# A change to a kernel

A Trainium2 kernel in raw Bass. Each change is traced through the code before it is run; then its result is given, and at the end why.

## The inputs

From the reference program:

~~~python
D_MODEL = 1024
BATCH = 1
SEQ = 256
DEPTH = 2
GRID_W = 64
CTX_LEN = 256
HEAD_DIM = 64
ROPE_THETA = 10000.0
NORM_EPS = 1e-6
NEG_INF = -1e30
SWA_HEADS = 8
SWA_KV_HEADS = 2
WINDOW = 128
BLOCK = 128
RWKV_HEADS = 8
RWKV_WIDTH = RWKV_HEADS * HEAD_DIM
DECAY_LORA = 64
AAA_LORA = 64
GATE_LORA = 128
RWKV_GN_EPS = 64e-5
DIFF_HEADS = 4
DIFF_V_DIM = 2 * HEAD_DIM
DIFF_SUBLN_EPS = 1e-5
N_BRANCHES = 3
D_FF = 2816
N_EXPERTS = 8
TOP_K = 2
D_FF_EXPERT = 3584
MOE_BLOCK = 128
N_DENSE = (DEPTH + 1) // 2
N_MOE = DEPTH // 2
SWA_Q = SWA_HEADS * HEAD_DIM
SWA_KV = SWA_KV_HEADS * HEAD_DIM
RWKV_SPLITS = (RWKV_WIDTH, RWKV_WIDTH, RWKV_WIDTH, DECAY_LORA, DECAY_LORA, AAA_LORA, AAA_LORA, GATE_LORA)
RWKV_COLS = 3 * RWKV_WIDTH + 2 * DECAY_LORA + 2 * AAA_LORA + GATE_LORA
DIFF_QK = DIFF_HEADS * 2 * HEAD_DIM
DIFF_V = DIFF_HEADS * DIFF_V_DIM
IN_SPLITS = (SWA_Q, SWA_KV, SWA_KV, RWKV_COLS, DIFF_QK, DIFF_QK, DIFF_V, N_BRANCHES * D_MODEL)
~~~

The reference program's inputs, by name, type and shape:

~~~text
x: float32 [1, 256, 1024]
c: float32 [1, 1024]
ctx: float32 [1, 256, 1024]
c_ctx: float32 [1024]
ada_w: float32 [2, 1024, 6144]
ada_b: float32 [2, 6144]
pre_mix_g: float32 [2, 1024]
post_mix_g: float32 [2, 1024]
pre_ffn_g: float32 [2, 1024]
post_ffn_g: float32 [2, 1024]
w_in: float32 [2, 1024, 7296]
swa_sink: float32 [2, 8]
rwkv_mu_prev: float32 [2, 1920]
rwkv_mu_next: float32 [2, 1920]
rwkv_w0: float32 [2, 2, 512]
rwkv_w_up: float32 [2, 2, 64, 512]
rwkv_a0: float32 [2, 2, 512]
rwkv_a_up: float32 [2, 2, 64, 512]
rwkv_g_up: float32 [2, 128, 512]
rwkv_k_k: float32 [2, 512]
rwkv_k_a: float32 [2, 512]
rwkv_r_k: float32 [2, 8, 64]
rwkv_lnx_g: float32 [2, 512]
rwkv_lnx_b: float32 [2, 512]
diff_lambda: float32 [2, 4, 64]
diff_subln_g: float32 [2, 128]
proj_swa: float32 [2, 512, 1024]
proj_rwkv: float32 [2, 512, 1024]
proj_diff: float32 [2, 512, 1024]
w_out: float32 [2, 1024, 1024]
ffn_w_gate: float32 [1, 1024, 2816]
ffn_w_up: float32 [1, 1024, 2816]
ffn_w_down: float32 [1, 2816, 1024]
router_w: float32 [1, 1024, 8]
moe_w_gate: float32 [1, 8, 1024, 3584]
moe_w_up: float32 [1, 8, 1024, 3584]
moe_w_down: float32 [1, 8, 3584, 1024]
~~~

## The kernel

This version passes the check below. Parts that the changes do not touch are left out, as marked.

~~~python
import math
from contextlib import ExitStack
import numpy as np
import concourse.bass as bass
from concourse import mybir
D = 1024
T = 512
SEQ = 256
KT = D // 128
HD = 64
CH = 64
NCH = T // CH
# ... lines 13 to 22 left out
KAPPA = math.exp(-0.5)
BWD = [3, 2, 1, 0, 7, 6, 5, 4]
# ... lines 25 to 33 left out
def tables():
# ... lines 35 to 40 left out
    for p in range(128):
        q = p % 64
        axis, half, i = q // 32, (q % 32) // 16, q % 16
# ... lines 44 to 50 left out
    eye = np.eye(128, dtype=f)
# ... lines 52 to 57 left out
    masks = [two(lambda d: later[d](c, r)), two(lambda d: later[d](c, r) | (c == r))]
# ... lines 59 to 62 left out
    masks = np.stack(masks, 1).reshape(128, -1)
# ... lines 64 to 68 left out
for _n, _w in [("eye", 128), ("perm", 128), ("swap", 128), ("blk", 128), ("ones", 128), ("cos", 256), ("sin", 256),
               ("band", 256), ("masks", 10 * 128), ("iota", 128),
# ... lines 71 to 74 left out
M_STRICT_T, M_INCL_T, M_LEVEL, M_PAIR_T, M_EYE = 0, 1, 2, 8, 9
class Ring:
    def __init__(self, banks, full, free):
        self.banks, self.full, self.free = banks, full, free
        self.made = self.taken = self.due = 0
        self.jobs = {}
    def claim(self):
        self.due = max(0, self.made - len(self.banks) + 1)
        return self.banks[self.made % len(self.banks)]
    def done(self, name=None):
        self.made += 1
        self.jobs[name] = self.made
    def take(self):
        self.taken += 1
        return self.banks[(self.taken - 1) % len(self.banks)]
# ... lines 90 to 109 left out
    def __call__(self, sem, k=1):
        self.n[sem.name] = self.n.get(sem.name, 0) + k
        return self.n[sem.name]
def trunk(nc, io, out, dbg=None, stop=None):
# ... lines 114 to 119 left out
    with ctx:
        def sb(name, shape, dt=f32):
            return ctx.enter_context(nc.sbuf_tensor(name, shape, dt))
        def sem(name):
            return ctx.enter_context(nc.semaphore(name))
        HT = sb("HT", [128, KT, T])
        AT = sb("AT", [128, KT, T])
        SLOTS, SLOT = 3, 4096
        WR = sb("WR", [128, SLOTS, SLOT])
        YA = sb("YA", [128, 4, T])
        YB = sb("YB", [128, 4, T])
        YC = sb("YC", [128, 4, T])
        tab = sb("tab", [128, TAB_W])
        vec = sb("vec", [128, 2 * VEC_L + 16])
        rep = sb("rep", [128, 2, 8 + 256])
        mods = sb("mods", [128, 48, 2])
        coef = sb("coef", [128, 4, KT, 2])
        silc = sb("silc", [128, KT, 2])
        muc = sb("muc", [128, RT_TILES])
        cvec = sb("cvec", [128, 32])
# ... lines 140 to 146 stand in the diff
        AR_W = 21100
        ar = sb("ar", [128, AR_W])
        def V(l, name, i=None):
            a, w = VEC[name]
            a += l * VEC_L
            return vec[:, a:a + w] if i is None else vec[:, a + i:a + i + 1]
# ... lines 153 to 155 left out
        eye, perm, swap, blk, ones = tb("eye"), tb("perm"), tb("swap"), tb("blk"), tb("ones")
        masks = tb("masks").rearrange("p (m d c) -> p m d c", m=10, d=2)
        def area(at, n, w=T):
            return ar[:, at:at + n * w].rearrange("p (n w) -> p n w", n=n)
        Rr, Rk, Rv, Rkk = area(0, 4), area(2048, 4), area(4096, 4), area(6144, 4)
        Ra = ar[:, 8192:12288].rearrange("p (d j t) -> p d j t", d=2, j=4)
        CW = CH + 1
# ... lines 163 to 181 stand in the diff
        Kd = area(5120, 4)
        Vt = area(7168, 4, 640)
        Pb = ar[:, 9728:9728 + 2048].rearrange("p (i c t) -> p i c t", i=2, c=2)
# ... lines 185 to 206 left out
        banks = [ctx.enter_context(nc.psum_tensor(f"bank{i}", [128, 512], f32))[:, :] for i in range(8)]
        A = Ring(banks[0:3], sem("a_full"), sem("a_free"))
        V_ = Ring(banks[3:6], sem("v_full"), sem("v_free"))
        S = Ring(banks[6:8], sem("s_full"), sem("s_free"))
        A2 = Ring(banks[0:3], sem("a2_full"), sem("a2_free"))
        V2 = Ring(banks[3:6], sem("v2_full"), sem("v2_free"))
        S2 = Ring(banks[6:8], sem("s2_full"), sem("s2_free"))
        flag_ready = sem("flag_ready")
        dve_step2 = sem("dve_step2")
        down_step = [sem("down_step_0"), sem("down_step_1")]
        w_in = [sem(f"weights_in_{i}") for i in range(SLOTS)]
        consts_in = sem("consts_in")
# ... lines 219 to 224 stand in the diff
        h_ready = sem("h_ready")
        sq_ready = sem("sq_ready")
        at_scaled = sem("at_scaled")
        at_ready = sem("at_ready")
        dve_step = sem("dve_step")
        act_step = sem("act_step")
        to_pe_a = sem("act_to_pe")
        to_pe_v = sem("vector_to_pe")
        to_act = sem("vector_to_act")
        to_dve = sem("act_to_vector")
        lam_in, lam_out = sem("exponent_ready"), sem("exponential_ready")
        to_pool = sem("vector_to_pool")
        p_ready = sem("p_ready")
        m_ready = sem("m_ready")
        es_ready = sem("es_ready")
# ... lines 240 to 242 left out
        def chunk(*parts):
            at, res = 0, []
# ... lines 245 to 250 left out
        for l in range(2):
# ... lines 252 to 275 left out
            else:
                chunk(kxn(io["router_w"][0], slice(0, NE)))
                first_moe = len(chunks)
                for e in range(NE):
# ... lines 280 to 282 left out
                    for j in range(ET // 4):
                        rows = slice(512 * j, 512 * j + 512)
                        chunk(kxn(io["moe_w_down"][0, e, rows, :], slice(0, D)))
        W = Stream(chunks, w_in, WR)
        W2 = Stream(chunks[first_moe:], [sem(f"overflow_weights_in_{i}") for i in range(SLOTS)], WR)
# ... lines 288 to 290 left out
        hq = [(q, h) for q in range(8) for h in range(2)]
        def pair(x, q, h):
            return x[64 * h:64 * h + 64, 64 * q:64 * q + 64]
# ... lines 294 to 299 stand in the diff
            if stop is not None and name == stop:
                done[0] = True
# ... lines 302 to 307 stand in the diff
        def _(pe):
            seen = Seen()
            pe.wait_ge(consts_in, 64)
            def mm(o, lhsT, rhs, first, last):
                return pe.matmul(o, lhsT, rhs, start=first, stop=last)
            def ada(l):
                if l == 0:
                    pe.wait_ge(silc_ready, seen(silc_ready))
                jobs = []
                def turn(j):
                    pe.wait_ge(A.free, jobs[j])
                    bank = V_.claim()
                    pe.wait_ge(V_.free, V_.due)
# ... lines 321 to 356 left out
            def recurrence_inputs(l):
# ... lines 358 to 385 left out
                for j in range(4):
                    bank = A.claim()
                    pe.wait_ge(A.free, A.due)
# ... lines 389 to 392 left out
                for j in range(4):
                    pe.wait_ge(to_pe_v, seen(to_pe_v))
                    bank = A.claim()
                    pe.wait_ge(A.free, A.due)
                    last = mm(bank, blk, tmpT[j % 2], True, True)
                    last.then_inc(A.full, 1)
                    A.done(("kknorm", l, j))
                for j in range(4):
                    pe.wait_ge(to_pe_v, seen(to_pe_v))
                    bank = V_.claim()
                    pe.wait_ge(V_.free, V_.due)
# ... lines 404 to 478 stand in the diff
                    for j in range(4):
                        pe.wait_ge(to_pe_v, seen(to_pe_v))
                        ring = V_ if what == "mean" else A
                        bank = ring.claim()
                        pe.wait_ge(ring.free, ring.due)
                        src = YA[:, j, c0:T] if what == "mean" else tmpO[j % 2][:, c0:T]
                        last = mm(bank[:, c0:T], blk, src, True, True)
                        last.then_inc(ring.full, 1)
                        ring.done(("gn" + what, l, j))
            def rope(l, tiles):
                for n, x in enumerate(tiles):
                    bank = V_.claim()
                    pe.wait_ge(V_.free, V_.due)
                    last = mm(bank[:, 0:SEQ], perm, x[:, SEQ:T], True, True)
                    last.then_inc(V_.full, 1)
                    V_.done(("rope", l, n))
# ... lines 495 to 500 stand in the diff
                pe.wait_ge(*landed())
                w = w8(arrive(), 256)
                feature_major(w, 1, 0, A, ("ks", l))
                bank = V_.claim()
                pe.wait_ge(V_.free, V_.due)
                for b in range(4):
                    for k in range(KT):
                        last = mm(bank[:, 128 * b:128 * b + 128], AT[:, k, 128 * b:128 * b + 128], w[:, k, 128:256],
# ... lines 509 to 538 left out
            def attention(l):
                its = items(l)
                def scores(n):
                    kind, u, qb = its[n]
# ... lines 543 to 553 left out
                def turn(n):
                    kind, u, qb = its[n]
# ... lines 556 to 562 left out
                def values(n):
                    kind, u, qb = its[n]
# ... lines 565 to 706 left out
            def experts(p, A, V_, S, W):
# ... lines 708 to 738 left out
                for e in range(NE):
# ... lines 740 to 761 left out
                    for h in range(2):
                        ys.append(S.banks[(S.made + h) % 2])
                        pe.wait_ge(S.free, max(0, S.made + h - 1))
                    for j in range(ET // 4):
                        pe.wait_ge(*W.landed())
                        w = W.arrive().rearrange("p (k n) -> p k n", k=4)
                        for k in range(4):
                            f_ = 4 * j + k
                            for h in range(2):
                                last = mm(ys[h], hidm[:, f_, :], w[:, k, 512 * h:512 * h + 512], f_ == 0, f_ == ET - 1)
                                if f_ == ET - 1:
                                    last.then_inc(S.full, 1)
# ... lines 774 to 777 left out
                        else:
                            W.release(S)
                combine(NE - 1)
            for l in range(2):
                if stage(f"ada{l}"):
                    ada(l)
                    norm(0)
                if stage(f"rwin{l}"):
                    recurrence_inputs(l)
                if stage(f"rwstep{l}"):
                    for i in range(NCH):
                        recurrence_step(l, i)
                    recurrence_output(l)
                if stage(f"attn{l}"):
                    attention_inputs(l)
                    attention(l)
                if stage(f"merge{l}"):
                    merge(l)
                if stage(f"ffn{l}"):
                    norm(C0s[l])
                    (ffn if l == 0 else moe)(l)
        done[0] = False
        marks.clear()
        @block.scalar
        def _(act):
# ... lines 803 to 806 left out
            def a(ins, s, wait=False):
                own[s.name] = own.get(s.name, 0) + 1
                ins.then_inc(s, 1)
                if wait:
                    act.wait_ge(s, own[s.name])
            def f(out, in_, func, **k):
                return act.activation(out, in_, func, **k)
            def free(ins, name=None):
                ins.then_inc(A.free, 1)
                if name is not None:
                    marks[name] = A.taken
# ... lines 818 to 829 left out
            def norm(l, c0, which):
# ... lines 831 to 837 left out
                for k in range(KT):
                    for s in range(c0 // SEQ, 2):
                        act.wait_ge(at_scaled, seen(at_scaled))
                        ins = f(AT[:, k, SEQ * s:SEQ * s + SEQ], AT[:, k, SEQ * s:SEQ * s + SEQ], ACT.Identity,
                                bias=mods[:, (0 if which == "mix" else 24) + k, s:s + 1])
                    a(ins, at_ready)
            def recurrence_inputs(l):
# ... lines 845 to 848 left out
                for d in range(2):
                    for j in range(4):
# ... lines 851 to 853 left out
                        if n >= 2:
                            act.wait_ge(to_act, seen(to_act))
# ... lines 856 to 862 left out
                act.wait_ge(V_.free, V_.jobs[(("rw", l, 3), 2)])
                a(f(sgd, gdin, ACT.Sigmoid), to_pe_a)
                for j in range(4):
                    bank = A.take()
                    act.wait_ge(A.full, A.taken)
                    free(f(YB[:, j, :], bank[:, :], ACT.Copy), ("g", l, j))
                act.wait_ge(to_act, seen(to_act, 2))
                for j in range(4):
                    bank = A.take()
                    act.wait_ge(A.full, A.taken)
                    if j:
# ... lines 874 to 909 stand in the diff
                    bank = A.take()
                    act.wait_ge(A.full, A.taken)
                    if j:
                        act.wait_ge(to_act, seen(to_act))
                    free(f(RS[:, 0, c0:T], bank[:, c0:T], ACT.Sqrt, bias=cvec[:, 1:2]), ("gnroot", l, j))
                act.wait_ge(to_act, seen(to_act))
# ... lines 916 to 927 left out
            def attention(l):
                its = items(l)
                for n in range(len(its) + 1):
                    if n < len(its):
                        kind, u, qb = its[n]
# ... lines 933 to 945 left out
                    if n >= 1:
                        kind, u, qb = its[n - 1]
# ... lines 948 to 1006 left out
            def experts(p, A, V_, S):
                for e in range(NE):
                    for j in range(ET // 2):
# ... lines 1010 to 1012 left out
                        if m >= 0:
                            act.wait_ge(V_.free, V_.jobs[("hid", p, m // (ET // 2), m % (ET // 2))])
                        f(htm[:, j % 2, :], bank[:, 0:2 * CAP], ACT.Silu).then_inc(A.free, 1)
                        marks[("silu", p, e, j)] = A.taken
                    if e:
                        act.wait_ge(V_.full, V_.jobs[("combine", p, e - 1)])
                    for h in range(2):
                        bank = S.take()
                        act.wait_ge(S.full, S.taken)
                        f(Ysb[:, 512 * h:512 * h + 512], bank[:, :], ACT.Copy).then_inc(S.free, 1)
            for l in range(2):
# ... lines 1024 to 1028 left out
                if stage(f"rwstep{l}"):
                    for i in range(NCH):
                        recurrence_step(l, i)
                    recurrence_output(l)
                if stage(f"attn{l}"):
                    attention_inputs(l)
                    attention(l)
                if stage(f"merge{l}"):
                    merge(l)
                if stage(f"ffn{l}"):
                    norm(l, C0s[l], "ffn")
                    (ffn if l == 0 else moe)(l)
            if done[0]:
                f(cvec[:, 30:31], cvec[:, 0:1], ACT.Copy).then_inc(act_step, 1)
        done[0] = False
        @block.vector
        def _(dve):
# ... lines 1046 to 1048 left out
            def v(ins, s=None, wait=True):
                s = s or chain[0]
                own[s.name] = own.get(s.name, 0) + 1
                ins.then_inc(s, 1)
                if wait:
                    dve.wait_ge(s, own[s.name])
            def vf(ins, wait=True):
                ins.then_inc(V_.free, 1)
                if wait:
                    dve.wait_ge(V_.free, V_.taken)
            TT, TS, STT = dve.tensor_tensor, dve.tensor_scalar, dve.scalar_tensor_tensor
# ... lines 1060 to 1077 left out
            def norm(l, c0, which):
# ... lines 1079 to 1081 left out
                for k in range(KT):
                    for s in range(c0 // SEQ, 2):
                        c = slice(SEQ * s, SEQ * s + SEQ)
                        v(STT(AT[:, k, c], HT[:, k, c], coef[:, ci, k, s:s + 1], RS[:, 1, c], ALU.mult, ALU.mult),
                          at_scaled, wait=False)
            def recurrence_inputs(l):
# ... lines 1088 to 1108 left out
                for n in range(8):
# ... lines 1110 to 1112 left out
                    for c in range(NCH):
# ... lines 1114 to 1118 left out
                        ins = dve.tensor_tensor_scan(o, onesw, i_, 0.0, ALU.mult, ALU.add)
# ... lines 1120 to 1123 left out
                for j in range(4):
                    v(TS(Rkk[:, j, :], Rk[:, j, :], V(l, "k_k", j), None, ALU.mult))
                    if j >= 2:
                        dve.wait_ge(A.full, A.jobs[("kknorm", l, j - 2)])
                    v(TT(tmpT[j % 2], Rkk[:, j, :], Rkk[:, j, :], ALU.mult), to_pe_v)
                for j in range(4):
                    dve.wait_ge(A.free, marks[("kkroot", l, j)])
# ... lines 1131 to 1133 left out
                dve.wait_ge(A.free, marks[("rate", l, 7)])
                v(TS(cv2, V(l, "k_a"), -2.0, 2.0, ALU.mult, ALU.add))
                def bonus_in(j):
# ... lines 1137 to 1139 left out
                    v(TT(t, t, Rk[:, j, :], ALU.mult))
                    v(STT(t, t, V(l, "r_k", j), Rr[:, j, :], ALU.mult, ALU.mult), to_pe_v)
                def bonus_out(j):
                    bank = V_.take()
                    dve.wait_ge(V_.full, V_.taken)
                    vf(STT(YC[:, j, :], bank[:, :], 64.0, Rv[:, j, :], ALU.mult, ALU.mult))
                for j in range(5):
                    if j < 4:
# ... lines 1148 to 1227 stand in the diff
                for j in range(4):
                    bank = V_.take()
                    dve.wait_ge(V_.full, V_.taken)
                    vf(TT(YA[:, j, c0:T], YA[:, j, c0:T], bank[:, c0:T], ALU.subtract))
                for j in range(4):
                    if j >= 2:
                        dve.wait_ge(A.full, A.jobs[("gnvar", l, j - 2)])
                    v(TT(tmpO[j % 2][:, c0:T], YA[:, j, c0:T], YA[:, j, c0:T], ALU.mult), to_pe_v)
                dve.wait_ge(A.free, marks[("g", l, 3)])
                for j in range(4):
                    y = YA[:, j, c0:T]
                    dve.wait_ge(A.free, marks[("gnroot", l, j)])
# ... lines 1240 to 1244 left out
            def attention_inputs(l):
                bank = V_.take()
                dve.wait_ge(V_.full, V_.taken)
                vf(dve.tensor_copy(Vt[:, :, 0:128], bank[:, :].rearrange("p (b n) -> p b n", b=4)), wait=False)
# ... lines 1249 to 1252 left out
                cs, sn = tb("cos"), tb("sin")
# ... lines 1254 to 1265 left out
            def attention(l):
# ... lines 1267 to 1269 left out
                def maxima(n):
                    kind, u, qb = its[n]
# ... lines 1272 to 1285 left out
                def normalise(n):
                    kind, u, qb = its[n]
# ... lines 1288 to 1301 left out
                def empty(n):
                    kind, u, qb = its[n]
# ... lines 1304 to 1306 left out
                    if kind == "s":
                        h = u % 2
                        ins = dve.tensor_copy(YA[64 * h:64 * h + 64, u // 2, qc], bank[64 * h:64 * h + 64, 0:128])
                    else:
                        ins = dve.tensor_copy(YC[:, u, qc], bank[:, 0:128])
# ... lines 1312 to 1322 left out
                for j in range(4):
                    dve.wait_ge(A.free, marks[("dfroot", l, j)])
                    v(dve.reciprocal(RS[:, 1, c0:T], RS[:, 0, c0:T]), to_act)
                    ins = STT(YC[:, j, c0:T], YC[:, j, c0:T], cvec[:, 7:8], RS[:, 1, c0:T], ALU.mult, ALU.mult)
# ... lines 1327 to 1401 left out
            def experts(p, A, V_):
                def take():
                    return V_.take()
# ... lines 1405 to 1408 left out
                def select(e):
                    for b in range(2):
                        r = rt[:, b, :]
                        ins = TS(Psel[:, e % 2, b, :], tb("iota"), r[:, 56 + e:57 + e], r[:, 48 + e:49 + e],
# ... lines 1413 to 1437 left out
                for e in range(NE):
                    if e < NE - 1:
                        select(e + 1)
                    for j in range(ET // 2):
                        dve.wait_ge(A.free, marks[("silu", p, e, j)])
# ... lines 1443 to 1457 left out
            for l in range(2):
                if stage(f"ada{l}"):
                    ada(l)
                    norm(l, 0, "mix")
                if stage(f"rwin{l}"):
                    recurrence_inputs(l)
                if stage(f"rwstep{l}"):
                    for i in range(NCH):
                        recurrence_step(l, i)
                    recurrence_output(l)
                if stage(f"attn{l}"):
                    attention_inputs(l)
# ... lines 1470 to 1475 left out
            v(dve.memset(cvec[:, 3:4], 0.0), to_pool)
            pool_n[0] = own[to_pool.name]
        @block.gpsimd
        def _(pool):
            pool.dma_start(tab[:, :], io["tables"]).then_inc(consts_in, 16)
            pool.dma_start(vec[:, :], io["vectors"]).then_inc(consts_in, 16)
# ... lines 1482 to 1496 stand in the diff
                pool.wait_ge(act_step, 1)
                env = dict(HT=HT, AT=AT, YA=YA, YB=YB, YC=YC, ar=ar, mods=mods, coef=coef, cvec=cvec)
                for name, dst in (dbg or {}).items():
                    pool.dma_start(dst, env[name][:, :, :]).then_inc(stored, 16)
                pool.wait_ge(stored, 16 * len(dbg or {}))
# ... lines 1502 to 1552 left out
~~~

## The check

Each version is built for the chip and then run in the instruction-level simulator with its race detector on. The run must end, and the outputs must be finite and agree with the reference within bounds. A version can fail by a data race, a semaphore race, a deadlock, NaN or inf, wrong values, a read of memory that it has not written, or a refusal by the build. The simulator fills memory that was never written with NaN and refuses most reads of bytes that still belong to an earlier tile.

## Change 1, to the kernel above

~~~diff
--- before.py
+++ after.py
@@ -140,7 +140,7 @@
         sink8, cv2 = cvec[:, 8:16], cvec[:, 16:20]
         st = sb("st", [128, 4, 2, 4])
         RS = sb("RS", [128, 2, T])
-        eS = sb("eS", [128, 2, 8])
+        eS = sb("eS", [128, 2, 2, 8])
         rt = sb("rt", [128, 2, 64])
         rti = sb("rti", [128, 2, 8], u32)
         flag = sb("flag", [1, 1], mybir.dt.int32)
@@ -163,19 +163,23 @@
         Rc = ar[:, 12288:12288 + 2 * 4 * NCH * CW].rearrange("p (d j c w) -> p d j c w", d=2, j=4, c=NCH)
         TR0 = 12288 + 2 * 4 * NCH * CW
         HTf = HT[:, :, :].rearrange("p k t -> p (k t)")
-        names = ["E1", "E2", "E3", "ba", "ka", "LT", "X", "XT"]
+        ATf = AT[:, :, :].rearrange("p k t -> p (k t)")
+        names = ["E10", "E20", "E30", "ba0", "ka0", "LT", "X", "XT"]
         tr = {n: HTf[:, i * 512:i * 512 + 512] for i, n in enumerate(names)}
-        names = ["MT", "RBT", "RKT", "bt", "kt", "at", "vt", "S"]
+        names = ["E11", "E21", "E31", "ba1", "ka1", "G", "U"]
+        tr.update({n: ATf[:, i * 512:i * 512 + 512] for i, n in enumerate(names)})
+        names = ["MT", "RBT", "RKT", "bt", "kt", "sq", "vt", "S"]
         tr.update({n: ar[:, TR0 + i * 512:TR0 + i * 512 + 512] for i, n in enumerate(names)})
-        tr.update({"T1": RS[:, 0, :], "Sr": RS[:, 1, :], "ra": tr["E1"], "aa": tr["E2"]})
+        tr.update({"T1": RS[:, 0, :], "Sr": RS[:, 1, :]})
+        for i in "01":
+            tr["ra" + i], tr["aa" + i] = tr["E1" + i], tr["E2" + i]
         CC = ar[:, TR0 + 8 * 512:TR0 + 8 * 512 + 8 * CW].rearrange("p (q w) -> p q w", q=8)
         assert TR0 + 8 * 512 + 8 * CW <= AR_W
-        Gm, Zm, W1T, Um = tr["ka"], tr["E3"], tr["aa"], tr["X"]
-        tmpT = [tr[n] for n in ("ba", "ka", "X", "XT", "MT", "RBT", "RKT", "bt", "kt")]
+        tmpT = [tr[n] for n in ("ba0", "ka0", "X", "XT", "MT", "RBT", "RKT", "bt", "kt")]
         tmpO = [tr["MT"], tr["RBT"]]
         thw, wdin, adin, gdin, sgd = tmpT[4:9]
-        sgt = [tr["E1"], tr["E2"]]
-        onesw = tr["E3"][:, 0:CH]
+        sgt = [tr["E10"], tr["E20"]]
+        onesw = tr["E30"][:, 0:CH]
         rowb = area(0, 2)
         Qs, Qd = area(0, 4), area(2048, 4)
         Ks = area(4096, 2)
@@ -219,6 +223,7 @@
         x_in = sem("x_in")
         spilled = sem("residual_spilled")
         reloaded = sem("residual_reloaded")
+        at_spilled, at_reloaded = sem("input_spilled"), sem("input_reloaded")
         stored = sem("stored")
         silc_ready = sem("silc_ready")
         coef_ready = sem("coef_ready")
@@ -294,6 +299,7 @@
         def items(l):
             qbs = range(2 if l else 0, 4)
             return ([("s", u, qb) for u in range(8) for qb in qbs] + [("d", h, qb) for h in range(4) for qb in qbs])
+        both = ((0, V_), (1, S))
         marks, pool_n = {}, [0]
         done, built = [False], set()
         def stage(name):
@@ -302,6 +308,7 @@
             if not done[0]:
                 built.add(name)
             return not done[0]
+        at_spill = nc.dram_tensor("input_spill", (D, T), f32, kind="Internal").ap()
         spill = nc.dram_tensor("residual_spill", (D, SEQ), f32, kind="Internal").ap()
         block = ctx.enter_context(nc.Block())
         @block.tensor
@@ -404,75 +411,63 @@
                     last = mm(bank, blk, tmpT[2 + j % 2], True, True)
                     last.then_inc(V_.full, 1)
                     V_.done(("bonus", l, j))
-            def grams(ring, lhs, rhs, name=None):
+            def products(ring, terms, d, name=None):
                 bank = ring.claim()
                 pe.wait_ge(ring.free, ring.due)
-                for q, h in hq:
-                    last = mm(pair(bank, q, h), pair(lhs, q, h), pair(rhs, q, h), True, True)
+                for q, h in hq[8 * d:8 * d + 8]:
+                    for n, (lhs, rhs) in enumerate(terms):
+                        last = mm(pair(bank, q, h), pair(lhs, q, h), pair(rhs, q, h), n == 0, n == len(terms) - 1)
                 last.then_inc(ring.full, 1)
                 ring.done(name)
-            def against_eye(ring, lhs, name=None):
-                bank = ring.claim()
-                pe.wait_ge(ring.free, ring.due)
-                for q, h in hq:
-                    last = mm(pair(bank, q, h), pair(lhs, q, h), eye[64 * h:64 * h + 64, 64 * h:64 * h + 64], True,
-                              True)
-                last.then_inc(ring.full, 1)
-                ring.done(name)
-            def recurrence_step(l, i):
-                y = not (l == 1 and i < 4)
-                pe.wait_ge(to_pe_v, seen(to_pe_v))
-                grams(V_, tr["aa"], tr["ba"])
-                grams(V_, tr["ba"], tr["aa"], ("LT", l, i))
+            def against_eye(lhs, name=None):
                 bank = A.claim()
                 pe.wait_ge(A.free, A.due)
                 for q, h in hq:
-                    c = i if q < 4 else BWD[i]
-                    last = mm(pair(bank, q, h), Rv[64 * h:64 * h + 64, q % 4, CH * c:CH * c + CH],
-                              eye[64 * h:64 * h + 64, 64 * h:64 * h + 64], True, True)
+                    last = mm(pair(bank, q, h), lhs(q, h), eye[64 * h:64 * h + 64, 64 * h:64 * h + 64], True, True)
                 last.then_inc(A.full, 1)
-                A.done(("vt", l, i))
-                against_eye(A, tr["ba"])
-                against_eye(A, tr["ka"])
-                against_eye(A, tr["aa"], ("at", l, i))
-                grams(V_, tr["ka"], tr["aa"], ("MT", l, i))
+                A.done(name)
+            def recurrence_step(l, i):
+                y = not (l == 1 and i < 4)
+                ra, aa, ba, ka = (tr[n + str(i % 2)] for n in ("ra", "aa", "ba", "ka"))
+                pe.wait_ge(to_pe_v, seen(to_pe_v))
+                for d, ring in both:
+                    products(ring, [(aa, ba)], d)
+                for d, ring in both:
+                    products(ring, [(ba, aa)], d, ("LT", l, i, d))
+                chunk_of = lambda q: i if q < 4 else BWD[i]
+                against_eye(lambda q, h: Rv[64 * h:64 * h + 64, q % 4, CH * chunk_of(q):CH * chunk_of(q) + CH],
+                            ("vt", l, i))
+                for d, ring in both:
+                    products(ring, [(ka, aa)], d)
+                against_eye(lambda q, h: pair(ba, q, h))
+                against_eye(lambda q, h: pair(ka, q, h))
                 if y:
-                    grams(V_, tr["ba"], tr["ra"])
-                    grams(V_, tr["ka"], tr["ra"], ("RKT", l, i))
+                    for d, ring in both:
+                        products(ring, [(ba, ra)], d)
+                    for d, ring in both:
+                        products(ring, [(ka, ra)], d)
+                for n in range(5):
+                    for d, ring in both:
+                        pe.wait_ge(ring.free, ring.jobs[("XT", l, i, d, n - 1) if n else ("LT", l, i, d)])
+                        products(ring, [(tr["LT"], tr["X"])], d, ("T1", l, i, d, n))
+                    for d, ring in both:
+                        pe.wait_ge(ring.free, ring.jobs[("T1", l, i, d, n)])
+                        if n < 4:
+                            products(ring, [(tr["XT"], tr["T1"])], d)
+                        products(ring, [(tr["T1"], tr["XT"])], d, ("XT", l, i, d, n))
                 pe.wait_ge(A.free, A.jobs[("vt", l, i)])
-                pe.wait_ge(V_.free, V_.jobs[("MT", l, i)])
-                grams(A, tr["MT"], tr["vt"], ("MV", l, i))
-                for n in range(5):
-                    pe.wait_ge(to_pe_v, seen(to_pe_v))
-                    grams(V_, tr["LT"], tr["X"], ("T1", l, i, n))
-                    pe.wait_ge(V_.free, V_.jobs[("T1", l, i, n)])
-                    if n < 4:
-                        grams(V_, tr["XT"], tr["T1"])
-                    grams(V_, tr["T1"], tr["XT"], ("XT", l, i, n))
-                pe.wait_ge(V_.free, V_.jobs[("XT", l, i, 4)])
-                pe.wait_ge(A.free, A.jobs[("MV", l, i)])
-                grams(A, tr["XT"], Gm)
-                grams(A, tr["at"], tr["XT"], ("W1T", l, i))
-                pe.wait_ge(A.free, A.jobs[("W1T", l, i)])
-                pe.wait_ge(to_pe_v, seen(to_pe_v))
-                grams(V_, W1T, tr["Sr"], ("U", l, i))
-                pe.wait_ge(V_.free, V_.jobs[("U", l, i)])
-                bank = V_.claim()
-                pe.wait_ge(V_.free, V_.due)
-                for q, h in hq:
-                    mm(pair(bank, q, h), pair(tr["bt"], q, h), pair(Um, q, h), True, False)
-                    last = mm(pair(bank, q, h), pair(tr["kt"], q, h), pair(tr["vt"], q, h), False, True)
-                last.then_inc(V_.full, 1)
-                V_.done(("S", l, i))
+                for d, ring in both:
+                    products(A, [(aa, tr["Sr"]), (tr["MT"], tr["vt"])], d, ("G", l, i, d))
+                for d, ring in both:
+                    pe.wait_ge(ring.free, ring.jobs[("XT", l, i, d, 4)])
+                    pe.wait_ge(A.free, A.jobs[("G", l, i, d)])
+                    products(A, [(tr["XT"], tr["G"])], d, ("U", l, i, d))
+                for d, ring in both:
+                    pe.wait_ge(A.free, A.jobs[("U", l, i, d)])
+                    products(ring, [(tr["bt"], tr["U"]), (tr["kt"], tr["vt"])], d, ("S", l, i, d))
                 if y:
-                    bank = V_.claim()
-                    pe.wait_ge(V_.free, V_.due)
-                    for q, h in hq:
-                        mm(pair(bank, q, h), pair(tr["Sr"], q, h), pair(tr["ra"], q, h), True, False)
-                        mm(pair(bank, q, h), pair(Um, q, h), pair(tr["RBT"], q, h), False, False)
-                        last = mm(pair(bank, q, h), pair(tr["vt"], q, h), pair(tr["RKT"], q, h), False, True)
-                    last.then_inc(V_.full, 1)
-                    V_.done(("Y", l, i))
+                    for d, ring in both:
+                        products(ring, [(tr["Sr"], ra), (tr["U"], tr["RBT"]), (tr["vt"], tr["RKT"])], d)
             def recurrence_output(l):
                 c0 = C0s[l]
                 for what in ("mean", "var"):
@@ -495,6 +490,7 @@
             def attention_inputs(l):
                 c0 = C0s[l]
                 w8 = lambda w, n: w[:, 0:KT * n].rearrange("p (k n) -> p k n", k=KT)
+                pe.wait_ge(at_reloaded, 16 * (l + 1))
                 pe.wait_ge(*landed())
                 feature_major(w8(arrive(), 512), 4, c0, A, ("qs", l))
                 release(A)
@@ -874,36 +870,37 @@
                         act.wait_ge(to_act, seen(to_act))
                     free(f(RS[:, 0, :], bank[:, :], ACT.Sqrt, scale=64.0), ("kkroot", l, j))
                 act.wait_ge(to_act, seen(to_act))
-            def recurrence_step(l, i):
-                y = not (l == 1 and i < 4)
+            def decays(l, i):
                 act.wait_ge(to_act, seen(to_act))
                 for d in range(2):
                     qs = slice(4 * d, 4 * d + 4)
                     inc = slice(1, CW) if d == 0 else slice(0, CH)
                     exc = slice(0, CH) if d == 0 else slice(1, CW)
-                    v = lambda x: x.rearrange("p (q w) -> p q w", q=8)[:, qs, :]
-                    f(v(tr["E1"]), CC[:, qs, inc], ACT.Exp, scale=-KAPPA)
-                    f(v(tr["E2"]), CC[:, qs, exc], ACT.Exp, scale=-KAPPA)
-                    f(v(tr["E3"]), CC[:, qs, inc], ACT.Exp, scale=KAPPA)
+                    v = lambda n: tr[n + str(i % 2)].rearrange("p (q w) -> p q w", q=8)[:, qs, :]
+                    f(v("E1"), CC[:, qs, inc], ACT.Exp, scale=-KAPPA)
+                    f(v("E2"), CC[:, qs, exc], ACT.Exp, scale=-KAPPA)
+                    f(v("E3"), CC[:, qs, inc], ACT.Exp, scale=KAPPA)
                     c = i if d == 0 else BWD[i]
-                    f(eS[:, 0, qs], Rc[:, d, :, c, 32], ACT.Exp, scale=-KAPPA)
+                    f(eS[:, i % 2, 0, qs], Rc[:, d, :, c, 32], ACT.Exp, scale=-KAPPA)
                     e = CH if d == 0 else 0
-                    ins = f(eS[:, 1, qs], CC[:, qs, e], ACT.Exp, scale=-KAPPA)
+                    ins = f(eS[:, i % 2, 1, qs], CC[:, qs, e], ACT.Exp, scale=-KAPPA)
                 a(ins, to_dve)
-                for n in ("vt", "bt", "kt", "at"):
+            def recurrence_step(l, i):
+                if i == 0:
+                    decays(l, 0)
+                    act.wait_ge(at_spilled, 16 * (l + 1))
+                for n in ("vt", "bt", "kt"):
                     bank = A.take()
                     act.wait_ge(A.full, A.taken)
                     free(f(tr[n], bank[:, :], ACT.Copy))
-                act.wait_ge(to_act, seen(to_act))
-                bank = A.take()
-                act.wait_ge(A.full, A.taken)
-                free(f(Gm, bank[:, :], ACT.Copy))
-                bank = A.take()
-                act.wait_ge(A.full, A.taken)
-                free(f(Zm, bank[:, :], ACT.Copy), ("Z", l, i))
-                bank = A.take()
-                act.wait_ge(A.full, A.taken)
-                free(f(W1T, bank[:, :], ACT.Copy))
+                if i < NCH - 1:
+                    decays(l, i + 1)
+                for n in ("G", "U"):
+                    for d in range(2):
+                        bank = A.take()
+                        act.wait_ge(A.full, A.taken)
+                        c = slice(256 * d, 256 * d + 256)
+                        free(f(tr[n][:, c], bank[:, c], ACT.Copy))
             def recurrence_output(l):
                 c0 = C0s[l]
                 for j in range(4):
@@ -1148,80 +1145,94 @@
                         bonus_in(j)
                     if j:
                         bonus_out(j - 1)
+            def chunks_of(i):
+                return i, BWD[i]
+            def centre(l, i):
+                for d in range(2):
+                    c = chunks_of(i)[d]
+                    ins = TT(CC[:, 4 * d:4 * d + 4, :], Rc[:, d, :, c, :],
+                             Rc[:, d, :, c, 32:33].to_broadcast([128, 4, CW]), ALU.subtract)
+                    v(ins, dve_step if d == 0 else to_act)
+            def operands(l, i):
+                y = not (l == 1 and i < 4)
+                dve.wait_ge(to_dve, seen(to_dve))
+                q3 = lambda n: tr[n + str(i % 2)].rearrange("p (q w) -> p q w", q=8)
+                ka = V(l, "k_a").unsqueeze(2).to_broadcast([128, 4, CH])
+                for d in range(2):
+                    c = slice(CH * chunks_of(i)[d], CH * chunks_of(i)[d] + CH)
+                    g = lambda n: q3(n)[:, 4 * d:4 * d + 4, :]
+                    v(STT(g("ka"), Ra[:, d, :, c], -1.0, ka, ALU.add, ALU.mult), wait=False)
+                    v(TT(g("ba"), Rkk[:, :, c], Ra[:, d, :, c], ALU.mult))
+                    v(STT(g("ka"), g("ka"), 1.0, Rk[:, :, c], ALU.add, ALU.mult), wait=False)
+                    v(TT(g("ba"), g("ba"), g("E3"), ALU.mult))
+                    if y:
+                        v(TT(g("ra"), Rr[:, :, c], g("E1"), ALU.mult), wait=False)
+                    v(STT(g("aa"), Rkk[:, :, c], -1.0, g("E2"), ALU.mult, ALU.mult))
+                    v(TT(g("ka"), g("ka"), g("E3"), ALU.mult), dve_step if d == 0 else to_pe_v, wait=(d == 0))
             def recurrence_step(l, i):
                 y = not (l == 1 and i < 4)
                 q3 = lambda x: x.rearrange("p (q w) -> p q w", q=8)
-                d3 = lambda x: x.rearrange("p (d q w) -> p d q w", d=2, q=4)
-                mk = lambda m: masks[:, m, :, :].unsqueeze(2).to_broadcast([128, 2, 4, 64])
-                cs = (i, BWD[i])
-                for d in range(2):
-                    ins = TT(CC[:, 4 * d:4 * d + 4, :], Rc[:, d, :, cs[d], :],
-                             Rc[:, d, :, cs[d], 32:33].to_broadcast([128, 4, CW]), ALU.subtract)
-                    v(ins, dve_step if d == 0 else to_act)
-                dve.wait_ge(to_dve, seen(to_dve))
-                for d in range(2):
-                    c = slice(CH * cs[d], CH * cs[d] + CH)
-                    g = lambda n: q3(tr[n])[:, 4 * d:4 * d + 4, :]
-                    ka = V(l, "k_a").unsqueeze(2).to_broadcast([128, 4, CH])
-                    if y:
-                        v(TT(g("ra"), Rr[:, :, c], g("E1"), ALU.mult), wait=False)
-                    v(STT(g("aa"), Rkk[:, :, c], -1.0, g("E2"), ALU.mult, ALU.mult), wait=False)
-                    v(TT(g("ba"), Rkk[:, :, c], Ra[:, d, :, c], ALU.mult), wait=False)
-                    v(STT(g("ka"), Ra[:, d, :, c], -1.0, ka, ALU.add, ALU.mult))
-                    v(STT(g("ka"), g("ka"), 1.0, Rk[:, :, c], ALU.add, ALU.mult), wait=False)
-                    v(TT(g("ba"), g("ba"), g("E3"), ALU.mult))
-                    v(TT(g("ka"), g("ka"), g("E3"), ALU.mult), dve_step if d == 0 else to_pe_v)
-                v(TT(q3(tr["Sr"]), q3(tr["S"]), eS[:, 0, :].unsqueeze(2).to_broadcast([128, 8, 64]), ALU.mult))
-                bank = V_.take()
-                dve.wait_ge(V_.full, V_.taken)
-                v(TT(d3(tr["X"]), d3(bank[:, :]), mk(M_LEVEL), ALU.mult), to_act)
-                vf(TT(d3(tr["X"]), d3(tr["X"]), mk(M_EYE), ALU.add))
-                bank = V_.take()
-                dve.wait_ge(V_.full, V_.taken)
-                v(TT(d3(tr["XT"]), d3(bank[:, :]), mk(M_PAIR_T), ALU.mult))
-                v(TT(d3(tr["XT"]), d3(tr["XT"]), mk(M_EYE), ALU.add), wait=False)
-                vf(TT(d3(tr["LT"]), d3(bank[:, :]), mk(M_STRICT_T), ALU.mult))
-                bank = V_.take()
-                dve.wait_ge(V_.full, V_.taken)
-                vf(TT(d3(tr["MT"]), d3(bank[:, :]), mk(M_STRICT_T), ALU.mult), wait=False)
+                mk = lambda m, d: masks[:, m, d, :].unsqueeze(1).to_broadcast([128, 4, 64])
+                def half(x, d):
+                    return x.rearrange("p (q w) -> p q w", q=8)[:, 4 * d:4 * d + 4, :]
+                def take(ring):
+                    return ring.take()
+                def masked(n, m):
+                    for d, ring in both:
+                        bank = take(ring)
+                        dve.wait_ge(ring.full, ring.taken)
+                        TT(half(tr[n], d), half(bank, d), mk(m, d), ALU.mult).then_inc(ring.free, 1)
+                if i == 0:
+                    centre(l, 0)
+                    dve.wait_ge(at_spilled, 16 * (l + 1))
+                    operands(l, 0)
+                v(TT(q3(tr["Sr"]), q3(tr["S"]), eS[:, i % 2, 0, :].unsqueeze(2).to_broadcast([128, 8, 64]), ALU.mult))
+                for d, ring in both:
+                    bank = take(ring)
+                    dve.wait_ge(ring.full, ring.taken)
+                    v(TT(half(tr["X"], d), half(bank, d), mk(M_LEVEL, d), ALU.mult))
+                    TT(half(tr["X"], d), half(tr["X"], d), mk(M_EYE, d), ALU.add).then_inc(ring.free, 1)
+                for d, ring in both:
+                    bank = take(ring)
+                    dve.wait_ge(ring.full, ring.taken)
+                    v(TT(half(tr["XT"], d), half(bank, d), mk(M_PAIR_T, d), ALU.mult))
+                    v(TT(half(tr["XT"], d), half(tr["XT"], d), mk(M_EYE, d), ALU.add), wait=False)
+                    TT(half(tr["LT"], d), half(bank, d), mk(M_STRICT_T, d), ALU.mult).then_inc(ring.free, 1)
+                masked("MT", M_STRICT_T)
                 if y:
-                    for n in ("RBT", "RKT"):
-                        bank = V_.take()
-                        dve.wait_ge(V_.full, V_.taken)
-                        vf(TT(d3(tr[n]), d3(bank[:, :]), mk(M_INCL_T), ALU.mult), wait=False)
-                v(dve.memset(cvec[:, 3:4], 0.0), to_pe_v)
+                    masked("RBT", M_INCL_T)
+                    masked("RKT", M_INCL_T)
+                if i < NCH - 1:
+                    centre(l, i + 1)
                 for n in range(5):
-                    bank = V_.take()
-                    dve.wait_ge(V_.full, V_.taken)
-                    vf(TT(d3(tr["T1"]), d3(bank[:, :]), mk(M_LEVEL + 1 + n), ALU.mult))
-                    if n < 4:
-                        bank = V_.take()
-                        dve.wait_ge(V_.full, V_.taken)
-                        vf(TT(tr["X"], bank[:, :], tr["X"], ALU.add), wait=False)
-                    bank = V_.take()
-                    dve.wait_ge(V_.full, V_.taken)
-                    vf(TT(tr["XT"], bank[:, :], tr["XT"], ALU.add))
-                    v(dve.memset(cvec[:, 3:4], 0.0), to_pe_v)
-                dve.wait_ge(A.free, marks[("Z", l, i)])
-                bank = V_.take()
-                dve.wait_ge(V_.full, V_.taken)
-                vf(TT(Um, bank[:, :], Zm, ALU.add))
-                bank = V_.take()
-                dve.wait_ge(V_.full, V_.taken)
-                vf(TT(tr["S"], bank[:, :], tr["Sr"], ALU.add))
-                v(TT(q3(tr["S"]), q3(tr["S"]), eS[:, 1, :].unsqueeze(2).to_broadcast([128, 8, 64]), ALU.mult))
+                    masked("T1", M_LEVEL + 1 + n)
+                    for d, ring in both:
+                        if n < 4:
+                            bank = take(ring)
+                            dve.wait_ge(ring.full, ring.taken)
+                            TT(half(tr["X"], d), half(bank, d), half(tr["X"], d), ALU.add).then_inc(ring.free, 1)
+                        bank = take(ring)
+                        dve.wait_ge(ring.full, ring.taken)
+                        TT(half(tr["XT"], d), half(bank, d), half(tr["XT"], d), ALU.add).then_inc(ring.free, 1)
+                    if n == 2 and i < NCH - 1:
+                        operands(l, i + 1)
+                for d, ring in both:
+                    bank = take(ring)
+                    dve.wait_ge(ring.full, ring.taken)
+                    TT(half(tr["S"], d), half(bank, d), half(tr["Sr"], d), ALU.add).then_inc(ring.free, 1)
+                for d, ring in both:
+                    dve.wait_ge(ring.free, ring.taken)
+                v(TT(q3(tr["S"]), q3(tr["S"]), eS[:, i % 2, 1, :].unsqueeze(2).to_broadcast([128, 8, 64]), ALU.mult))
                 if y:
-                    bank = V_.take()
-                    dve.wait_ge(V_.full, V_.taken)
-                    for d in range(2):
-                        c = slice(CH * cs[d], CH * cs[d] + CH)
-                        ins = TT(YA[:, :, c], q3(bank[:, :])[:, 4 * d:4 * d + 4, :], YA[:, :, c], ALU.add)
-                        if d == 0:
-                            v(ins)
-                        else:
-                            vf(ins)
+                    for d, ring in both:
+                        c = slice(CH * chunks_of(i)[d], CH * chunks_of(i)[d] + CH)
+                        bank = take(ring)
+                        dve.wait_ge(ring.full, ring.taken)
+                        TT(YA[:, :, c], half(bank, d), YA[:, :, c], ALU.add).then_inc(ring.free, 1)
             def recurrence_output(l):
                 c0 = C0s[l]
+                dve.wait_ge(V_.free, V_.taken)
+                dve.wait_ge(S.free, S.taken)
                 v(dve.memset(cvec[:, 3:4], 0.0), to_pool)
                 for j in range(4):
                     v(dve.memset(cvec[:, 3:4], 0.0), to_pe_v)
@@ -1482,15 +1493,27 @@
             pool.dma_start(rep[:, :, :], io["repeated"]).then_inc(consts_in, 32)
             xt = io["xt"].rearrange("(k p) t -> p k t", p=128)
             pool.dma_start(HT[:, :, :], xt).then_inc(x_in, 16)
+            at_dram = at_spill.rearrange("(k p) t -> p k t", p=128)
+            def spill_input(l):
+                pool.wait_ge(at_ready, KT * (1 + 2 * l))
+                pool.dma_start(at_dram, AT[:, :, :]).then_inc(at_spilled, 16)
+            def reload_input(l):
+                pool.wait_ge(at_spilled, 16 * (l + 1))
+                pool.dma_start(AT[:, :, :], at_dram).then_inc(at_reloaded, 16)
+            if "rwin0" in built:
+                spill_input(0)
             if "rwstep0" in built:
                 pool.wait_ge(to_pool, 1)
+                reload_input(0)
                 pool.dma_start(HT[:, :, :], xt).then_inc(reloaded, 16)
             if "rwin1" in built:
                 pool.wait_ge(h_ready, 2 * KT)
                 pool.dma_start(spill.rearrange("(k p) t -> p k t", p=128), HT[:, :, SEQ:T]).then_inc(spilled, 16)
+                spill_input(1)
             if "rwstep1" in built:
                 pool.wait_ge(spilled, 16)
                 pool.wait_ge(to_pool, 2)
+                reload_input(1)
                 pool.dma_start(HT[:, :, SEQ:T], spill.rearrange("(k p) t -> p k t", p=128)).then_inc(reloaded, 16)
             if done[0]:
                 pool.wait_ge(to_pool, pool_n[0])
~~~

### Trace

1. The diff in order.
- `eS` becomes `[128, 2, 2, 8]`, indexed by step parity.
- Trial buffers: E/ba/ka split into a "0" set in HT and a "1" set plus `G`, `U` in AT; `at` becomes `sq`; `Gm`, `Zm`, `W1T`, `Um` go.
- New semaphores `at_spilled`, `at_reloaded`; new DRAM tensor `input_spill`.
- `both = ((0, V_), (1, S))`: direction 1 moves to ring S, banks 6 and 7.
- PE: `grams` becomes `products`, on half a bank per direction; G and U products use ring A.
- PE attention waits for `at_reloaded`.
- ACT: `decays` is split out; three copies, then G and U by halves.
- DVE: `centre`, `operands`, `masked`; takes from both rings; new ends in `recurrence_output`.
- Pool: spill and reload of AT.

2. Buffers. HT set: 8 names of 512 columns fill 4096 = KT*T. AT set: 7 names use 3584 of 4096. The `ar` set is still 8 names, so `TR0 + 8*512 + 8*CW` is unchanged: 12288 + 4160 + 4096 + 520 = 21064, under 21100. `eS` grows by 64 bytes. `tmpT` and `sgt` keep their former places through "ba0", "ka0", "E10", "E20", "E30".

3. AT reuse. Is AT overwritten before it is saved? Pool waits `at_ready` at KT, 8 for l=0; norms then add 8 for ffn and 8 for the next mix, giving 24 = KT*3 for l=1. ACT waits `at_spilled` at 16*(l+1) before G, U or `decays(l, 1)`; DVE waits the same before `operands`. The projections' last reads of AT lie on PE before its "vt" job, whose A.full ACT awaits before `decays(l, 1)`. Closed by these waits.

4. Decay handshake. `centre` raises `to_act` once, in its d=1 half; `decays` consumes one and raises `to_dve` once; `operands` consumes one and raises `to_pe_v` once. Steps 0 to 7 make eight of each. `centre(l, i+1)` overwrites CC only after `operands(l, i)` has passed `to_dve`, so ACT has finished reading it. Counts match.

5. Accumulation flags. In `products` each pair runs all its terms before the next pair begins, so a later start clears only bits of finished groups in that bank and quadrant. The Trainium skill's PSUM page says start clears bits and not data. No partial sum is lost.

6. Solve loop waits on PE. "LT" free covers X, LT and XT halves of its direction, since DVE writes those before the increment. `Sr` is written with a wait before them, so the G product is covered too. MT's free precedes XT's on the same ring. "U" free on A comes after the copies of bt and kt, which were earlier ACT jobs whose increments the count includes. Closed for each direction.

7. Ring S counts on the maker's side. For l=0 and d=1, one step makes 2 + 1 + 2 jobs of masks (aa·ba, LT, MT, RBT, RKT), 5 + 4 + 5 = 14 in the loop, then S and Y: 21. Eight steps make 168 jobs on S. PE is traced first, so `S.made` includes them.

8. Ring S counts on the taker's side. `take` does `self.taken += 1` on the one Ring object shared by all engine blocks. Before the change V_ was taken by DVE in the recurrence and A by ACT. Who takes S? In ACT's `experts`: `bank = S.take()`, `act.wait_ge(S.full, S.taken)`, twice per expert, 8 experts: 16 takes at least. The printed DVE `experts(p, A, V_)` is not even handed S. The scalar block is traced before the vector block, so on entry to the vector block `S.taken` is at least 16, plus whatever attention added on ACT. Between the blocks the printed line is only `done[0] = False`.

9. Does anything reset it? The diff adds no assignment to `taken`. Lines 1046-1048 at the head of the vector block are left out; three names used there, `seen`, `own` and `chain`, need definitions. A reset is not printed, and the verdict rests on printed lines.

10. DVE, l=0, i=0. The X loop: d=0 takes V_, waits V_.full and proceeds. Then d=1: `ring.take()` makes `S.taken` at least 17; `dve.wait_ge(ring.full, ring.taken)` asks S.full >= 17. PE has by then made S jobs 1 (aa·ba) and 2 (LT). Its third claim, for MT, computes due = 2 - 2 + 1 = 1 and waits S.free >= 1. Only the DVE's `.then_inc(ring.free, 1)` can supply that, and DVE is stopped before its first S free. ACT frees S only in later stages. PE and DVE wait on each other with S.full at 2.

11. Would a hidden reset save it? With `S.taken` at 0 for DVE, ACT's own trace would still lack the 168 + (4*18 + 4*21 = 156) = 324 S jobs that DVE takes. Totals are even, so the bank parity fits, but ACT's `wait_ge(S.full, S.taken)` in `experts` would be met hundreds of increments early, and the copy to `Ysb` would race with PE. So the ring accounting fails on that path as well, later and as a data race.

12. Remaining places. `recurrence_output` waits `S.free` at `S.taken`, suffering from the same offset. `reload_input` waits for `to_pool`, which DVE raises after all S and V_ frees, so AT's last use of `ra1`, `U` and `G` precedes the reload. PE attention then waits `at_reloaded`. These close apart from the counter.

13. Weighing. The counter mismatch is met at the first S take in the first recurrence step, on every schedule, ahead of the possible later race. The expected first failure is a deadlock between DVE on S.full and PE on S.free; the doubt is the unseen lines that could adjust `taken`.

Verdict before the run: it deadlocks (chance of passing: 12 in 100).

### Result

The version deadlocked.

~~~text
DeadlockException: Deadlock detected!
simulate(): machine quiescent with 64 timeline(s) still parked — deadlock:
  core 0 I-22211: parked on SemWait { wait: SyncWait { sync_type: semaphore, id: 100, ant_name: Some("a_full"), wait_mode: sem_ge_imm, wait_value: Some(39), wait_reg: None }, receive_overhead_ns: 8 }
  core 0 I-25044: parked on SemWait { wait: SyncWait { sync_type: semaphore, id: 104, ant_name: Some("s_full"), wait_mode: sem_ge_imm, wait_value: Some(113), wait_reg: None }, receive_overhead_ns: 7 }
[cut]
~~~

## Trying a fix

Steps 8, 10 and 11 found it: `s_full` at 113 is the DVE's first `S` take after 112 inherited; `a_full` at 39 is likely ACT behind the stalled PE. Each taker needs PE's `S` position, so ACT must skip the recurrence jobs too. The message is cut.

~~~diff
--- before.py
+++ after.py
@@ -430,4 +430,5 @@
                 y = not (l == 1 and i < 4)
                 ra, aa, ba, ka = (tr[n + str(i % 2)] for n in ("ra", "aa", "ba", "ka"))
+                S.jobs[("step", l, i)] = S.made
                 pe.wait_ge(to_pe_v, seen(to_pe_v))
                 for d, ring in both:
@@ -471,4 +472,5 @@
             def recurrence_output(l):
                 c0 = C0s[l]
+                S.jobs[("steps", l)] = S.made
                 for what in ("mean", "var"):
                     for j in range(4):
@@ -903,4 +905,5 @@
                         free(f(tr[n][:, c], bank[:, c], ACT.Copy))
             def recurrence_output(l):
+                S.taken = S.jobs[("steps", l)]
                 c0 = C0s[l]
                 for j in range(4):
@@ -1174,4 +1177,5 @@
                 q3 = lambda x: x.rearrange("p (q w) -> p q w", q=8)
                 mk = lambda m, d: masks[:, m, d, :].unsqueeze(1).to_broadcast([128, 4, 64])
+                S.taken = S.jobs[("step", l, i)]
                 def half(x, d):
                     return x.rearrange("p (q w) -> p q w", q=8)[:, 4 * d:4 * d + 4, :]
~~~

PE is traced first, so its recorded `S.made` gives the DVE the right count and bank at each step, and carries ACT past 168 and 156 recurrence jobs. The handover of `S.free` between ACT and the DVE is ordered by `to_dve` one way and by the waits in `recurrence_output` the other. The risk is a left-out DVE use of `S`, or a race in the new buffers that the deadlock hid. Passing is likelier than not. Chance of passing: 77 in 100.

The patched version passed the check.

The pass confirms that the inherited `S.taken` was the fault. The patch cures it, adds no wait and gives up no part of the change; it was not run on a chip. The 112 inherited is the printed 113 less the one take; which ACT takes add up to it rests on left-out lines. Another place remains: in a build stopped after the recurrence, Pool's dump of `AT` does not wait for `at_reloaded`. No shown run tried such a build.

## Why change 1 failed

The rule comes from the code: a `Ring` has one `taken`, advanced while each engine block is traced, and `wait_ge(ring.full, ring.taken)` bakes that count in. Before the change the printed DVE lines took nothing from `S`, so one running count served its single taker.

A chip would hang too: the waits are unsatisfiable in the program itself, which the Trainium skill's page on debugging hangs lists as a cause. Not run there.

The trace in hindsight. Steps 8 and 10 decided it and hold. Step 10's "at least 17" agrees with the printed wait for 113. Recounted: 21 S jobs per full step and 18 without outputs, so 168 for l=0, 156 for l=1, 324 together; area end 21064.

Step 9 rested on left-out lines; the printed wait makes a reset to zero there very unlikely. Step 11's early waits on ACT are real in the arithmetic but were not run alone. It named them only in `experts`; any ACT takes between the first recurrence and `experts`, likely in the first attention, would be met early as well. The patched version moves ACT's count on in `recurrence_output`, which covers both. The trace left the unordered AT dump in stopped builds unmentioned.

To carry over. When a change gives a ring a second consuming engine, check that each engine's take count enters each phase at the number of jobs that the producer has made by then. A count shared at build time advances in the order in which the blocks are traced, not in the order in which the engines run.
